# A change to a kernel

A Trainium2 kernel in Tile. Each change is traced through the code before it is run; then its result is given, and at the end why.

## The inputs

From the reference program:

~~~python
D_MODEL = 1024
BATCH = 1
SEQ = 512
DEPTH = 2
N_MEM = 256
N_A_LAYERS = DEPTH // 2
N_B_LAYERS = DEPTH - N_A_LAYERS
QBLOCK = 128
TOK_HEADS = 12
HEAD_DIM = 64
MEM_HEADS = 4
MEM_HEAD_DIM = 64
TOK_WIDTH = TOK_HEADS * HEAD_DIM
MEM_WIDTH = MEM_HEADS * MEM_HEAD_DIM
MIX_WIDTH = TOK_WIDTH + MEM_WIDTH
MLA_Q_RANK = 256
MLA_KV_RANK = 128
MLA_NOPE = 64
MLA_ROPE = 32
MLA_V = HEAD_DIM
ROPE_THETA = 10000.0
MLA_IN = MLA_Q_RANK + MLA_KV_RANK + MLA_ROPE + MEM_WIDTH
NSA_GROUPS = 2
NSA_HPG = TOK_HEADS // NSA_GROUPS
NSA_BRANCHES = 3
CMP_LEN = 32
CMP_STRIDE = 16
CMP_HIDDEN = 256
SEL_LEN = 64
SEL_TOPK = 16
WINDOW = 512
NSA_IN = TOK_WIDTH + TOK_HEADS * NSA_BRANCHES + MEM_WIDTH
NSA_KV = NSA_BRANCHES * 2 * NSA_GROUPS * HEAD_DIM
D_FF = 2816
DN_ALPHA = (2 * DEPTH) ** 0.25
DN_BETA = (8 * DEPTH) ** -0.25
LN_EPS = 1e-5
RMS_EPS = 1e-6
NEG = -1e30
FORCE_BONUS = 1e4
kernel_name = "yoco_mla_nsa_macaron_deepnorm_mem"
_drawn_inputs = setup_inputs
def setup_inputs(seed: int = 0) -> dict:
    key = jax.random.key(seed)
    ks = jax.random.split(key, 20)
    def nrm(k, shape, fan_in, gain=1.0):
        return jax.random.normal(k, shape, jnp.float32) * (gain * fan_in ** -0.5)
    def gain(k, shape):
        return 1.0 + 0.02 * jax.random.normal(k, shape, jnp.float32)
    return {
        "x": jax.random.normal(ks[0], (BATCH, SEQ, D_MODEL), jnp.float32),
        "mem": jax.random.normal(ks[1], (BATCH, N_MEM, D_MODEL), jnp.float32),
        "ln_g": gain(ks[2], (DEPTH, 3, D_MODEL)),
        "ln_b": 0.02 * jax.random.normal(ks[3], (DEPTH, 3, D_MODEL), jnp.float32),
        "ffn_w_gu": nrm(ks[4], (DEPTH, 2, D_MODEL, 2 * D_FF), D_MODEL),
        "ffn_w_down": nrm(ks[5], (DEPTH, 2, D_FF, D_MODEL), D_FF, DN_BETA),
        "w_mem_kv": nrm(ks[6], (DEPTH, D_MODEL, 2 * MEM_WIDTH), D_MODEL),
        "w_out": nrm(ks[7], (DEPTH, MIX_WIDTH, D_MODEL), MIX_WIDTH, DN_BETA),
        "mla_w_in": nrm(ks[8], (N_A_LAYERS, D_MODEL, MLA_IN), D_MODEL),
        "mla_q_norm_g": gain(ks[9], (N_A_LAYERS, MLA_Q_RANK)),
        "mla_kv_norm_g": gain(ks[10], (N_A_LAYERS, MLA_KV_RANK)),
        "mla_w_uq": nrm(ks[11], (N_A_LAYERS, MLA_Q_RANK, TOK_HEADS * (MLA_NOPE + MLA_ROPE)), MLA_Q_RANK),
        "mla_w_ukv": nrm(ks[12], (N_A_LAYERS, MLA_KV_RANK, TOK_HEADS * (MLA_NOPE + MLA_V)), MLA_KV_RANK),
        "nsa_w_in": nrm(ks[13], (N_B_LAYERS, D_MODEL, NSA_IN), D_MODEL),
        "nsa_w_kv": nrm(ks[14], (D_MODEL, NSA_KV), D_MODEL),
        "cmp_pos": 0.1 * jax.random.normal(ks[15], (2, CMP_LEN, HEAD_DIM), jnp.float32),
        "cmp_w1": nrm(ks[16], (2, CMP_LEN * HEAD_DIM, CMP_HIDDEN), CMP_LEN * HEAD_DIM),
        "cmp_b1": 0.02 * jax.random.normal(ks[17], (2, CMP_HIDDEN), jnp.float32),
        "cmp_w2": nrm(ks[18], (2, CMP_HIDDEN, HEAD_DIM), CMP_HIDDEN),
    }
def setup_inputs(seed=0):
    import zlib
    import numpy as np
    out = dict(_drawn_inputs(seed))
    spreads = {}
    factors = {'mla_q_norm_g': 8.0,
     'mla_kv_norm_g': 8.0,
     'cmp_pos': 5.886,
     'cmp_b1': 28.247,
     'mem': 3.036,
     'w_mem_kv': 2.87}
    for name, (base, spread) in spreads.items():
        noise = np.random.default_rng([zlib.crc32(name.encode()), seed]).standard_normal(out[name].shape)
        drawn = base * np.exp(spread * noise) if base else spread * noise
        out[name] = __import__('jax').numpy.asarray(drawn.astype(out[name].dtype))
    for name, factor in factors.items():
        out[name] = (out[name] * factor).astype(out[name].dtype)
    return out
~~~

## The kernel

This version passes the check below. Parts that the changes do not touch are left out, as marked.

~~~python
import math
from contextlib import ExitStack
import numpy as np
import concourse.bass as bass
import concourse.tile as tile
from concourse import mybir
from concourse._compat import with_exitstack
F32 = mybir.dt.float32
F32R = mybir.dt.float32r
BF16 = mybir.dt.bfloat16
AF = mybir.ActivationFunctionType
ALU = mybir.AluOpType
AX = mybir.AxisListType
PSUM = bass.MemoryType.PSUM
P = 128
T = 512
D = 1024
NT = 4
NKT = 8
NFF = 22
HEADS = 12
NPAIR = 6
ALPHA = 4.0 ** 0.25
LN_EPS = 1e-5
# ... lines 25 to 31 stand in the diff
def _unit_order():
    order = []
    def ffn(l, f, s):
        for m0, n in GROUPS:
            for m in range(m0, m0 + n):
                for g in range(2):
                    order.append(("gu", (l, f, m, g), 1024, s))
# ... lines 39 to 73 left out
def tile_trunk(ctx: ExitStack, tc, a: dict, out):
    nc = tc.nc
    order = _unit_order()
    const = ctx.enter_context(tc.tile_pool(name="const", bufs=1))
# ... lines 78 to 81 left out
    class W:
        pos = 0
# ... lines 84 to 89 left out
    def prep():
# ... lines 91 to 104 left out
        eng = nc.gpsimd if W.scope is None else nc.vector
# ... lines 106 to 115 left out
    def ahead(look):
        while W.done < len(order) and W.done <= W.pos + look:
            s = order[W.done][3]
            if s is not None and s != W.scope and not (W.scope is None and W.early < 3):
                break
            if s is not None and W.scope is None:
                W.early += 1
            prep()
    def split(hi, lo, src, scale=None, eng=None):
        eng = eng or nc.vector
        if scale is None:
            nc.scalar.copy(hi, src)
            eng.tensor_tensor(lo, src, hi.bitcast(F32), op=ALU.subtract)
        else:
            nc.scalar.mul(hi, src, scale)
            nc.vector.scalar_tensor_tensor(lo, src, scale, hi.bitcast(F32),
                                           op0=ALU.mult, op1=ALU.subtract)
    def zero(t):
        nc.vector.memset(t.bitcast(F32), 0.0)
    cst = const.tile([P, 400], F32, name="cst")
# ... lines 136 to 149 stand in the diff
    class PS:
        pass
    def psum_pool(side, name):
        old = getattr(PS, side + "_st", None)
        if old is not None:
            old.close()
        st = ExitStack()
        pool = st.enter_context(tc.tile_pool(name=f"{name}_{side}", bufs=1, space=PSUM, side=side,
                                             reuse_waits="tile"))
        setattr(PS, side, pool)
        setattr(PS, side + "_st", st)
    def bank(i):
        i %= 8
        return (PS.left if i < 5 else PS.right).tile([P, 512], F32, tag=f"b{i}", name="bank")
    def stile():
# ... lines 165 to 174 stand in the diff
        return PS.right.tile([P, 512], F32, tag="o", name="o")
    def open_f(scope):
        F.st = ExitStack()
        F.xp = F.st.enter_context(tc.tile_pool(name=f"xp{scope}", bufs=1, reuse_waits="tile"))
        W.extra = F.st.enter_context(tc.tile_pool(name=f"wx{scope}", bufs=3, reuse_waits="tile"))
        F.sm = F.st.enter_context(tc.tile_pool(name=f"sm{scope}", bufs=2, reuse_waits="tile"))
        F.x = [F.xp.tile([P, D], F32, name=f"x{t}") for t in range(NT)]
# ... lines 182 to 188 left out
    def right_pool(name, bufs=1):
        st = ExitStack()
        pool = st.enter_context(tc.tile_pool(name=name, bufs=bufs, side="right", reuse_waits="tile"))
        return st, pool
    def load_gb(l, i):
        F.g = F.xp.tile([P, D], F32, tag="g", name="g")
        F.b = F.xp.tile([P, D], F32, tag="b", name="b")
# ... lines 196 to 198 left out
        F.xhi = F.xp.tile([P, NKT, T], F32R, tag="xhi", name="xhi")
        F.xlo = F.xp.tile([P, NKT, T], F32R, tag="xlo", name="xlo")
    def residual(t, ps, first, last):
        st = F.sm.tile([P, 4], F32, name="st") if last else None
# ... lines 203 to 208 left out
    def norm_tile(t, st, spill=None, final=False):
# ... lines 210 to 213 left out
        nc.scalar.activation(junk, x, AF.Square, bias=nmu, accum_out=ss)
        nc.vector.scalar_tensor_tensor(x, x, nmu, F.g, op0=ALU.add, op1=ALU.mult)
        nc.vector.tensor_scalar(ss, ss, 1.0 / D, LN_EPS, op0=ALU.mult, op1=ALU.add)
        nc.gpsimd.tensor_tensor(rstd, ss, mhalf[:, 0:1], op=ALU.pow)
        nc.vector.scalar_tensor_tensor(x, x, rstd, F.b, op0=ALU.mult, op1=ALU.add)
# ... lines 219 to 231 left out
    def mm3(ps, ahi, alo, bhi, blo, first, last):
        nc.tensor.matmul(ps, lhsT=ahi, rhs=bhi, start=first, stop=False)
        nc.tensor.matmul(ps, lhsT=ahi, rhs=blo, start=False, stop=False)
        nc.tensor.matmul(ps, lhsT=alo, rhs=bhi, start=False, stop=last)
# ... lines 236 to 263 left out
    def ffn(l, f, i, halves, spill=None, final=False, mid=None, hook=None):
        hst, hp = right_pool(f"h{l}{f}")
        load_gb(l, i)
        for gi, (m0, n) in enumerate(GROUPS):
# ... lines 268 to 289 left out
            for j in range(j0, n):
                pp = []
# ... lines 292 to 297 left out
            last = gi == len(GROUPS) - 1
            if gi == 2 and mid is not None:
                mid()
            def on_tile(t, ps):
                st = residual(t, ps, gi == 0, last)
# ... lines 303 to 313 left out
        M.st, M.mp = right_pool("memp")
# ... lines 315 to 320 left out
    def memory_kv():
        mhi, mlo, mp = M.hi, M.lo, M.mp
        for l in range(2):
            kv = mp.tile([P, 1024], F32, name="kv", bufs=1)
# ... lines 325 to 332 left out
            for j in range(2):
                ps = bank(2 + j)
                js = slice(j * P, (j + 1) * P)
# ... lines 336 to 341 left out
        M.st.close()
    def flipped(pget, js, par, eng):
        tb = ttile()
        for c, (j, i) in enumerate(js):
            nc.tensor.transpose(tb[:, c * P:(c + 1) * P], pget(i, j), ident)
        n = len(js) * P
# ... lines 348 to 368 stand in the diff
        F.kv = kv = F.mp.tile([P, 1024], F32, tag="mx1", name="mkv")
        nc.sync.dma_start(kv, m_dram[l])
        F.qm = [mix_tile(5), mix_tile(4)]
        F.km = [mix_tile(3), mix_tile(2)]
        for pr in range(2):
            km = F.km[pr]
            nc.gpsimd.memset(km[0:64, :, 256:512].bitcast(F32), 0.0)
            nc.gpsimd.memset(km[64:128, :, 0:256].bitcast(F32), 0.0)
# ... lines 377 to 425 stand in the diff
            for g in list(live):
                try:
                    next(g)
                except StopIteration:
                    live.remove(g)
    def mla_in(cT):
        tst, tp = right_pool("mtmp", 2)
# ... lines 433 to 476 left out
    def mla_heads(cT):
        st = ExitStack()
        hp = st.enter_context(tc.tile_pool(name="mh", bufs=1, reuse_waits="tile"))
        F.pt = hp
# ... lines 481 to 487 left out
        uv, uk, uq, qts, pbuf = [], [], {}, {}, {}
        def vproj(t):
            if not uv:
                uv.append(unit("wuv", (), 2))
            whi, wlo = uv[0]
            q = slice(t * P, (t + 1) * P)
            for g in range(2):
                p = jtile()
                c = slice(g * 384, g * 384 + 384)
# ... lines 497 to 513 stand in the diff
                if not uk:
                    uk.append(unit("wuk", (), 1))
                p = jtile()
                c = slice(pr * P, (pr + 1) * P)
                mm3(p, uk[0][0][:, c], uk[0][1][:, c], cT[:, 0, 2, :], cT[:, 1, 2, :], True, True)
                for e in range(2):
                    r = slice(64 * e, 64 * e + 64)
                    k = kx[e][pr % 2]
                    split(k[r, 0, :], k[r, 1, :], p[r, :])
                if pr % 2 == 0:
                    uq[0] = unit("wuq", (pr // 2,), 1)
                yield
            p = jtile()
            for k in range(2):
                o = ((pr % 2) * 2 + par) * 256 + k * P
                mm3(p, uq[0][0][:, o:o + P], uq[0][1][:, o:o + P], cT[:, 0, k, :], cT[:, 1, k, :],
                    k == 0, k == 1)
# ... lines 531 to 552 stand in the diff
                q = slice(i * P, (i + 1) * P)
                n = (i + 1) * P
                nk = max(n, 256)
                po = pp[:, P_OFF[i]:P_OFF[i] + n]
                mm3(s[:, :nk], qt[:, 0, q], qt[:, 1, q], k[:, 0, :nk], k[:, 1, :nk], True, False)
# ... lines 558 to 585 stand in the diff
    def shared_pool():
        S.st = ExitStack()
        sp = S.st.enter_context(tc.tile_pool(name="shared", bufs=1, reuse_waits="tile"))
# ... lines 589 to 597 stand in the diff
        nc.scalar.copy(S.ko[0:64, 1, :], alk[0:64, :])
        pos = zp.tile([P, 2, 16], F32, name="pos")
        nc.gpsimd.dma_start(pos, a["cpos"])
        b1 = zp.tile([64, 2, 256], F32, name="b1")
        nc.gpsimd.dma_start(b1, a["cmp_b1"].to_broadcast([64, 2, 256]))
        ws = [unit("wkf", (i,), 4) for i in range(4)]
        ps = [bank(i) for i in range(4)]
# ... lines 605 to 608 left out
        for j in range(2):
# ... lines 610 to 615 left out
            for e in range(2):
# ... lines 617 to 620 left out
                nc.vector.tensor_tensor(zf[:, :, :, 0:31], win,
                                        pos[:, j, 8 * e:8 * e + 8, None, None].to_broadcast([P, 8, 2, 31]),
                                        op=ALU.add)
                zv = zh[:, :, 8 * e:8 * e + 8, :].rearrange("p s a (g n) -> p s a g n", g=2)
                split(zv[:, 0], zv[:, 1], zf)
# ... lines 626 to 636 stand in the diff
            q = slice(t * P, (t + 1) * P)
            for k in range(NKT):
                hi, lo = wv[k // 4]
                c = slice(k % 4 * 256, k % 4 * 256 + 256)
                mm3(p[:, 0:256], F.xhi[:, k, q], F.xlo[:, k, q], hi[:, c], lo[:, c], k == 0, k == NKT - 1)
            nc.scalar.copy(S.v[:, t], p[:, 0:256].rearrange("p (r d) -> p r d", r=2))
        for j in range(2):
# ... lines 644 to 666 left out
            p = bank(4 + j)
            for k in range(2):
                w = slice(k * P, (k + 1) * P)
                if j == 0:
                    mm3(p[:, 0:64], hi[:, w], lo[:, w], hT[:, 0, k, :], hT[:, 1, k, :], k == 0, k == 1)
# ... lines 672 to 685 stand in the diff
        def gates_qmem(t):
            ps = bank(t)
            q = slice(t * P, (t + 1) * P)
            for k in range(NKT):
                hi, lo = ws[k // 3]
# ... lines 691 to 697 stand in the diff
                nc.tensor.transpose(pt[:, b * P:(b + 1) * P], c[:, b * P:(b + 1) * P], ident)
# ... lines 699 to 705 stand in the diff
        for i in range(3):
# ... lines 707 to 848 stand in the diff
        m = F.mix[MIXORDER[k]]
        return m[:, 0, t * P:(t + 1) * P], m[:, 1, t * P:(t + 1) * P]
    def out_early(l):
        F.wo, F.acc = [], {t: pair(t) for t in range(2)}
        for k in range(NOUT):
            F.wo.append(unit("wo", (l, MIXORDER[k]), NOUT - 1 - k))
            for t in range(2):
                prod(F.acc[t], F.wo[k], out_lhs(k, t), k == 0, False)
                yield
    def out_proj(l):
# ... lines 859 to 865 left out
        def on_tile(t, ps):
            st = residual(t, ps, True, True)
# ... lines 868 to 875 left out
    sst, sp = right_pool("x0")
# ... lines 877 to 891 left out
    F.mix = {}
    mst, F.mp = right_pool("mix0")
# ... lines 894 to 911 left out
    zst.close()
    F.mix = {}
    mst, F.mp = right_pool("mix1")
# ... lines 915 to 926 stand in the diff
    out_proj(1)
    mst.close()
    ffn(1, 1, 2, True, final=True)
    close_f()
    S.st.close()
    PS.left_st.close()
    PS.right_st.close()
    assert W.pos == len(order)
def _slopes(n):
    def pow2(k):
        s = 2.0 ** (-8.0 / k)
        return [s ** (i + 1) for i in range(k)]
    c = 2 ** math.floor(math.log2(n))
    return np.asarray(pow2(c) + pow2(2 * c)[0::2][:n - c], np.float32)
def _round12(v):
    m, e = np.frexp(np.asarray(v, np.float64))
    return np.ldexp(np.round(m * 4096.0) / 4096.0, e)
def _constants():
    f = np.float32
    c = {}
    cst = np.zeros((P, 400), f)
# ... lines 948 to 957 stand in the diff
    freq = (f(10000.0) ** (-np.arange(16, dtype=f) / f(16))).astype(f)
    ang = (np.arange(T, dtype=f)[:, None] * freq[None, :]).astype(f)
    co, si = np.cos(ang.astype(np.float64)), np.sin(ang.astype(np.float64))
    rope = np.zeros((P, 2, NT, 32), f)
    ct = np.concatenate([co, co], 1).reshape(NT, P, 32).transpose(1, 0, 2)
    sn = np.concatenate([-si, si], 1).reshape(NT, P, 32).transpose(1, 0, 2)
    rope[:, 0], rope[:, 1] = ct, sn
    c["rope"] = rope
    sc = 96.0 ** -0.5
    cs = np.zeros((P, 2, T), f)
    cosr = np.concatenate([co, co], 1).T * sc
    sinr = np.concatenate([-si, si], 1).T * sc
    cs[0:64, 0] = sc
    cs[64:96, 0], cs[96:128, 0] = cosr, sinr
    cs[0:32, 1], cs[32:64, 1] = cosr, sinr
# ... lines 973 to 982 stand in the diff
        for r in range(4):
            alk[base + r] = pos - (128 * r + 64)
        alk[base + 4:base + 6] = 1.0
        alk[base + 6:base + 12] = alk[base:base + 6]
# ... lines 987 to 1004 stand in the diff
    o = {}
    x = g["x"][0]
    o["x"] = x.reshape(NT, P, D)
    o["xT"] = x.T.reshape(2, 4, P, 2, 256).transpose(3, 0, 2, 1, 4)
    o["memT"] = g["mem"][0].T.reshape(NKT, P, 256).transpose(1, 0, 2)
# ... lines 1010 to 1030 left out
    nope, x1, x2 = wq[..., 0:64], wq[..., 64:80], wq[..., 80:96]
# ... lines 1032 to 1041 left out
    kv = g["nsa_w_kv"].reshape(8, P, 3, 2, P)
# ... lines 1043 to 1066 left out
~~~

## The check

Each version is built for the chip and then run in the instruction-level simulator with its race detector on. The run must end, and the outputs must be finite and agree with the reference within bounds. A version can fail by a data race, a semaphore race, a deadlock, NaN or inf, wrong values, a read of memory that it has not written, or a refusal by the build. The simulator fills memory that was never written with NaN and refuses most reads of bytes that still belong to an earlier tile. Tile gives a tile its slot at its first write; tiles of one tag take their slots in the order in which the code first writes them, while other ready work may be reordered; a deadlock over slots is found when the kernel is built.

## Change 1, to the kernel above

~~~diff
--- before.py
+++ after.py
@@ -25,7 +25,7 @@
 RMS_EPS = 1e-6
 NEG = -1e30
 GROUPS = ((0, 6), (6, 6), (12, 4), (16, 6))
-NKEY = 32 + 1024
+NKEY = 1024
 MIXORDER = (6, 7, 0, 1, 2, 3, 4, 5)
 P_OFF = (0, 128, 384, 768)
 GELU_C = math.sqrt(2.0 / math.pi)
@@ -136,14 +136,12 @@
     nc.gpsimd.dma_start(cst, a["cst"])
     ident = cst[:, 0:128]
     valid = cst[:, 384:385]
-    cbf = const.tile([P, 512], BF16, name="cbf")
+    cbf = const.tile([P, 384], BF16, name="cbf")
     nc.vector.tensor_copy(cbf[:, 0:256], cst[:, 0:256])
     nc.vector.tensor_copy(cbf[:, 256:384], cst[:, 128:256])
-    nc.vector.tensor_copy(cbf[:, 384:512], cst[:, 256:384])
     identb = cbf[:, 0:128]
     maskb = cbf[:, 128:256]
     maskb2 = cbf[:, 128:384]
-    cmaskb = cbf[:, 384:512]
     mhalf = cst[:, 385:387]
     class F:
         pass
@@ -165,10 +163,10 @@
         return PS.left.tile([P, 512], F32, tag="s", name="s", bufs=3)
     def jtile():
         return PS.left.tile([P, 512], F32, tag="j", name="j", bufs=2)
-    def s3tile():
-        return PS.left.tile([P, 1536], F32, tag="s3", name="s3")
     def s2tile():
-        return PS.left.tile([P, 1024], F32, tag="s2", name="s2")
+        return PS.left.tile([P, 1024], F32, tag="s2", name="s2", bufs=2)
+    def s1tile():
+        return PS.left.tile([P, 512], F32, tag="s1", name="s1")
     def ttile():
         return PS.right.tile([P, 512], F32, tag="t", name="tb", bufs=2)
     def otile():
@@ -348,21 +346,26 @@
         pt = F.pt.tile([P, T], F32, tag=f"pt{par}", name="pt", bufs=2)
         (nc.scalar.copy if eng else nc.vector.tensor_copy)(pt[:, :n], tb[:, :n])
         return pt
-    def causal_values(pget, v, first, last, fine, acts):
-        groups = (([(0, 0), (0, 1), (0, 2), (0, 3)], ((0, 0, 512, 0),)),
-                  ([(1, 1), (1, 2), (1, 3)], ((1, 0, 384, 128),)),
-                  ([(2, 2), (2, 3), (3, 3)], ((2, 0, 256, 256), (3, 256, 384, 384))))
-        for g, (js, segs) in enumerate(groups):
-            pts = []
-            for e in range(2):
-                pts.append(flipped(lambda i, j: pget(e, i, j), js, e, acts[g][e]))
-                if fine and not e:
-                    yield
-            yield
-            for j, c0, c1, q0 in segs:
-                for e in range(2):
-                    nc.tensor.matmul(F.o[64 * e:64 * e + 64, q0:512], lhsT=v(e, j), rhs=pts[e][:, c0:c1],
-                                     start=first and j == 0, stop=last and j == 3)
+    GROUPS_J = (([(0, 0), (0, 1), (0, 2), (0, 3)], ((0, 0, 512, 0),)),
+                ([(1, 1), (1, 2), (1, 3)], ((1, 0, 384, 128),)),
+                ([(2, 2), (2, 3), (3, 3)], ((2, 0, 256, 256), (3, 256, 384, 384))))
+    def causal_values(schedule, branches, pget, v, last, eng):
+        groups = [(r, js, segs) for r in range(branches) for js, segs in GROUPS_J]
+        pts = {}
+        for n, part in enumerate(schedule):
+            if n:
+                yield
+            for word in part.split():
+                g = int(word[1:])
+                r, js, segs = groups[g]
+                if word[0] in "ab":
+                    e = "ab".index(word[0])
+                    pts[g, e] = flipped(lambda i, j: pget(e, r, i, j), js, e, eng(g, e))
+                    continue
+                for j, c0, c1, q0 in segs:
+                    for e in range(2):
+                        nc.tensor.matmul(F.o[64 * e:64 * e + 64, q0:512], lhsT=v(e, r, j), rhs=pts[g, e][:, c0:c1],
+                                         start=r == 0 and j == 0, stop=last and r == branches - 1 and j == 3)
     def mix_tile(k):
         return F.mp.tile([P, 2, T], F32R, tag=f"mx{k}", name="mix")
     def memory_operands(l):
@@ -377,49 +380,62 @@
             for r, c in ((0, 0), (64, 256)):
                 split(km[r:r + 64, 0, c:c + 256], km[r:r + 64, 1, c:c + 256],
                       kv[r:r + 64, pr * 256:pr * 256 + 256])
-    def memory_scores(u, pp, nm, rs, stile):
-        pr, par = divmod(u, 2)
-        c = slice(par * 256, par * 256 + 256)
-        for g in stile():
-            s, i0, n = g
-            for i in range(i0, i0 + n):
-                q = slice(i * P, (i + 1) * P)
-                mm3(s[:, (i - i0) * 256:(i - i0 + 1) * 256], F.qm[pr][:, 0, q], F.qm[pr][:, 1, q],
-                    F.km[pr][:, 0, c], F.km[pr][:, 1, c], True, True)
-            sv = s[:, 0:n * 256].rearrange("p (i m) -> p i m", m=256)
-            nc.vector.tensor_reduce(nm[:, i0:i0 + n], sv, axis=AX.X, op=ALU.max, negate=True)
-            for i in range(i0, i0 + n):
-                nc.scalar.activation(pp[:, i * 256:(i + 1) * 256], sv[:, i - i0, :], AF.Exp,
-                                     bias=nm[:, i:i + 1], accum_out=rs[:, i:i + 1])
+    def memory_scores(tile):
+        F.pm = []
+        for u in range(4):
+            pr, par = divmod(u, 2)
+            c = slice(par * 256, par * 256 + 256)
+            pp = F.mp.tile([P, NT, 256], F32, tag=("mx6", "mx7", "mx0", "mx3")[u], name="pm")
+            nm = F.mp.tile([P, NT], F32, tag="nm", name="nm", bufs=2)
+            rs = F.mp.tile([P, NT], F32, tag="rs", name="rs", bufs=2)
+            for g in range(2):
+                s = tile(2 * u + g)
+                g2 = slice(2 * g, 2 * g + 2)
+                for i in range(2):
+                    q = slice((2 * g + i) * P, (2 * g + i + 1) * P)
+                    mm3(s[:, i * 256:(i + 1) * 256], F.qm[pr][:, 0, q], F.qm[pr][:, 1, q],
+                        F.km[pr][:, 0, c], F.km[pr][:, 1, c], True, True)
+                sv = s.rearrange("p (i m) -> p i m", m=256)
+                nc.vector.tensor_reduce(nm[:, g2], sv, axis=AX.X, op=ALU.max, negate=True)
+                for i in range(2):
+                    t = 2 * g + i
+                    nc.scalar.activation(pp[:, t], sv[:, i], AF.Exp, bias=nm[:, t:t + 1], accum_out=rs[:, t:t + 1])
+                if not g:
+                    yield
+            nc.vector.reciprocal(rs, rs)
+            nc.gpsimd.tensor_tensor(pp, pp, rs[:, :, None].to_broadcast([P, NT, 256]), op=ALU.mult)
+            F.pm.append(pp)
             yield
-        nc.vector.reciprocal(rs[:, 0:NT], rs[:, 0:NT])
-        pv = pp[:, 0:1024].rearrange("p (i m) -> p i m", m=256)
-        nc.gpsimd.tensor_tensor(pv, pv, rs[:, 0:NT, None].to_broadcast([P, NT, 256]), op=ALU.mult)
-    def memory_values(pr, pps):
-        F.o = otile()
-        for j in range(2):
-            pts = []
-            for e in range(2):
-                pts.append(flipped(lambda i, j: pps[e][:, i * 256 + j * P:i * 256 + (j + 1) * P],
-                                   [(j, i) for i in range(NT)], e, e))
+    def memory_values():
+        for pr in range(2):
+            F.o = otile()
+            for j in range(2):
+                pts = []
+                for e in range(2):
+                    pts.append(flipped(lambda i, j: F.pm[2 * pr + e][:, i, j * P:(j + 1) * P],
+                                       [(j, i) for i in range(NT)], e, e))
                 yield
-            for e in range(2):
-                c = 512 + j * 256 + (2 * pr + e) * 64
-                nc.tensor.matmul(F.o[64 * e:64 * e + 64, :], lhsT=F.kv[:, c:c + 64], rhs=pts[e],
-                                 start=j == 0, stop=j == 1)
-        put_mix(6 + pr)
+                for e in range(2):
+                    c = 512 + j * 256 + (2 * pr + e) * 64
+                    nc.tensor.matmul(F.o[64 * e:64 * e + 64, :], lhsT=F.kv[:, c:c + 64], rhs=pts[e],
+                                     start=j == 0, stop=j == 1)
+            put_mix(6 + pr)
     def put_mix(k):
         m = mix_tile(k)
         F.mix[k] = m
         split(m[:, 0, :], m[:, 1, :], F.o)
-    def pipeline(stage0, stage1, stage2, tail):
-        n = 2 + NPAIR
-        for k in range(n + 1):
-            gens = [st(v) for st, v in ((stage1, k), (stage2, k - 1)) if 0 <= v < n] + [stage0(k)]
-            if k == n:
-                psum_pool("left", "out")
-                gens.append(tail())
-            run_all(*gens)
+    def paced(n, gen):
+        for _ in range(n):
+            next(gen, None)
+            yield
+        for _ in gen:
+            pass
+    def pipeline(scores, others, values, tail):
+        for _ in scores:
+            next(others, None)
+            next(values, None)
+        psum_pool("left", "out")
+        run_all(values, tail, others)
     def run_all(*gens):
         live = list(gens)
         while live:
@@ -497,17 +513,19 @@
                 mm3(p[:, 0:384], cT[:, 0, 2, q], cT[:, 1, 2, q], whi[:, c], wlo[:, c], True, True)
                 (nc.vector.tensor_copy if g else nc.scalar.copy)(va[:, t, c], p[:, 0:384])
                 yield
-        def stage0(k):
-            if k == 0:
-                for t in range(NT):
-                    yield from vproj(t)
-            elif k < 2 + NPAIR:
-                for e in range(2):
-                    if k < 1 + NPAIR:
-                        yield from project(2 * (k - 1) + e)
-            else:
-                ahead(2)
-                yield
+        def others():
+            for t in range(NT):
+                yield from vproj(t)
+                if t > 1:
+                    yield from project(t - 2)
+            for u in range(2, HEADS):
+                if u % 2 == 0:
+                    yield
+                    yield
+                yield from project(u)
+                if u % 2:
+                    yield
+                    yield
         def project(u):
             pr, par = divmod(u, 2)
             if par == 0:
@@ -531,22 +549,16 @@
             f = hp.tile([P, T], F32, tag="f", name="f", bufs=2)
             qt = hp.tile([P, 2, T], F32R, tag="qt", name="qt", bufs=4)
             nc.vector.tensor_tensor(f, p, cs[:, par, :], op=ALU.mult)
-            split(qt[:, 0, :], qt[:, 1, :], f, eng=nc.gpsimd)
+            split(qt[:, 0, :], qt[:, 1, :], f, eng=nc.vector if u < 2 else nc.gpsimd)
             qts[u] = qt
             yield
-        def stage1(pr):
-            for u in (2 * pr, 2 * pr + 1):
-                yield from head(u)
         def head(u):
             nm = hp.tile([P, NT], F32, tag="nm", name="nm", bufs=3)
             rs = hp.tile([P, NT], F32, tag="rs", name="rs", bufs=3)
-            pp = hp.tile([P, 1280], F32, tag="p", name="pp", bufs=4)
+            pp = hp.tile([P, 1280], F32, tag="p", name="pp", bufs=5)
             pbuf[u] = pp
-            if u < 4:
-                yield from memory_scores(u, pp, nm, rs, lambda: ((stile(), i, 2) for i in (0, 2)))
-                return
-            pr, par = divmod(u - 4, 2)
-            qt = qts.pop(u - 4)
+            pr, par = divmod(u, 2)
+            qt = qts.pop(u)
             k = kx[par][pr % 2]
             for i in (3, 2, 1, 0):
                 s = stile()
@@ -558,28 +570,34 @@
                 nc.tensor.matmul(s[:, i * P:n], lhsT=identb, rhs=maskb, start=False, stop=True)
                 nc.vector.tensor_reduce(nm[:, i:i + 1], s[:, :n], axis=AX.X, op=ALU.max, negate=True)
                 nc.scalar.activation(po, s[:, :n], AF.Exp, bias=nm[:, i:i + 1], accum_out=rs[:, i:i + 1])
+                if i in (2, 0):
+                    nc.vector.tensor_scalar(rs[:, i:i + 2], rs[:, i:i + 2], 1e-30, None, op0=ALU.max)
+                    nc.vector.reciprocal(rs[:, i:i + 2], rs[:, i:i + 2])
+                    for t in (i, i + 1):
+                        po = pp[:, P_OFF[t]:P_OFF[t] + (t + 1) * P]
+                        nc.gpsimd.tensor_tensor(po, po, rs[:, t:t + 1].to_broadcast([P, (t + 1) * P]), op=ALU.mult)
                 yield
-            nc.vector.tensor_scalar(rs, rs, 1e-30, None, op0=ALU.max)
-            nc.vector.reciprocal(rs, rs)
-            for i in (0, 1, 2, 3):
-                po = pp[:, P_OFF[i]:P_OFF[i] + (i + 1) * P]
-                nc.gpsimd.tensor_tensor(po, po, rs[:, i:i + 1].to_broadcast([P, (i + 1) * P]), op=ALU.mult)
-        def stage2(pr):
+        def values(pr):
             pps = [pbuf.pop(2 * pr), pbuf.pop(2 * pr + 1)]
-            yield
-            yield
-            if pr < 2:
-                yield from memory_values(pr, pps)
-                return
-            pr -= 2
             F.o = otile()
-            def pget(e, i, j):
+            def pget(e, r, i, j):
                 return pps[e][:, P_OFF[i] + j * P:P_OFF[i] + (j + 1) * P]
-            def v(e, j):
+            def v(e, r, j):
                 return va[:, j, (2 * pr + e) * 64:(2 * pr + e) * 64 + 64]
-            yield from causal_values(pget, v, True, True, True, ((1, 0), (1, 0), (1, 0)))
+            yield from causal_values(SCHED, 1, pget, v, True, lambda g, e: (g + e) % 2)
             put_mix(pr)
-        pipeline(stage0, stage1, stage2, lambda: out_early(0))
+        SCHED = ("a0", "b0", "", "x0 a1", "b1", "x1 a2", "b2", "", "x2")
+        def scores():
+            yield from memory_scores(lambda n: stile())
+            for u in range(HEADS):
+                yield from head(u)
+        def all_values():
+            for _ in range(6):
+                yield
+            yield from paced(12, memory_values())
+            for pr in range(NPAIR):
+                yield from values(pr)
+        pipeline(scores(), others(), all_values(), out_early(0))
         st.close()
     class S:
         pass
@@ -589,9 +607,11 @@
         S.ke = sp.tile([P, 2, NKEY], F32R, name="ke")
         S.ko = sp.tile([P, 2, NKEY], F32R, name="ko")
         S.v = sp.tile([P, NT, 2, P], F32, name="sv")
-        S.vc = sp.tile([P, 2, P], F32R, name="svc")
+        S.kc = sp.tile([P, 2, 2, P], F32R, name="skc")
+        S.vc = sp.tile([P, 2, P], F32, name="svc")
     def shared_kv(zp):
-        nc.gpsimd.memset(S.vc.bitcast(F32), 0.0)
+        nc.gpsimd.memset(S.kc.bitcast(F32), 0.0)
+        nc.gpsimd.memset(S.vc, 0.0)
         alk = zp.tile([P, NKEY], F32, tag="z2", name="alk")
         nc.gpsimd.dma_start(alk, a["alk"])
         nc.scalar.copy(S.ke[64:128, 1, :], alk[64:128, :])
@@ -626,11 +646,11 @@
             zz.append(zh)
         for r in range(2):
             for t, rows in ((S.ke, slice(0, 64)), (S.ko, slice(64, 128))):
-                kv = t[rows, :, 32:NKEY].rearrange("p s (b r k) -> p s r b k", r=2, k=P)
+                kv = t[rows].rearrange("p s (b r k) -> p s r b k", r=2, k=P)
                 src = ps[2 + r][rows, :].rearrange("p (b k) -> p b k", k=P)
                 split(kv[:, 0, r], kv[:, 1, r], src)
-        nc.sync.dma_start(S.ke[64:128, 0, 32:].bitcast(F32), S.ke[0:64, 0, 32:].bitcast(F32))
-        nc.sync.dma_start(S.ko[0:64, 0, 32:].bitcast(F32), S.ko[64:128, 0, 32:].bitcast(F32))
+        nc.sync.dma_start(S.ke[64:128, 0].bitcast(F32), S.ke[0:64, 0].bitcast(F32))
+        nc.sync.dma_start(S.ko[0:64, 0].bitcast(F32), S.ko[64:128, 0].bitcast(F32))
         wv = [unit("wvv", (i,), 4) for i in range(2)]
         for t in range(NT):
             p = bank(4 + t)
@@ -672,14 +692,51 @@
                 else:
                     mm3(p[0:64, 0:128], hT[:, 0, k, :], hT[:, 1, k, :], hi[:, w], lo[:, w], k == 0, k == 1)
             if j == 0:
-                split(S.ke[0:64, 0, 0:32], S.ke[0:64, 1, 0:32], p[0:64, 0:32])
-                split(S.ko[64:128, 0, 0:32], S.ko[64:128, 1, 0:32], p[64:128, 32:64])
-                nc.sync.dma_start(S.ke[64:128, 0, 0:32].bitcast(F32), S.ke[0:64, 0, 0:32].bitcast(F32))
-                nc.sync.dma_start(S.ko[0:64, 0, 0:32].bitcast(F32), S.ko[64:128, 0, 0:32].bitcast(F32))
+                for v in range(2):
+                    for e in range(2):
+                        r, c, n = slice(64 * e, 64 * e + 64), slice(64 * v + 32 * e, 64 * v + 32 * e + 32), 32 * e
+                        split(S.kc[r, v, 0, c], S.kc[r, v, 1, c], p[r, n:n + 32])
             else:
-                split(S.vc[0:32, 0, 0:64], S.vc[0:32, 1, 0:64], p[0:32, 0:64])
-                split(S.vc[32:64, 0, 64:128], S.vc[32:64, 1, 64:128], p[32:64, 64:128])
-    def nsa_in(gt, qf):
+                for v in range(2):
+                    for e in range(2):
+                        r, c = 64 * v + 32 * e, slice(64 * e, 64 * e + 64)
+                        nc.scalar.copy(S.vc[r:r + 32, v, c], p[32 * e:32 * e + 32, c])
+    def query(pr, qf, qx):
+        q = qf[:, pr].bitcast(F32)
+        for e in range(2):
+            qt = qx[e].bitcast(F32)
+            r, o = (slice(64 * e, 64 * e + 64), slice(64 - 64 * e, 128 - 64 * e))
+            n = 64 if pr < 2 else 12
+            nc.gpsimd.dma_start(qx[e][o.start:o.start + n, 1, :], a["alq"][pr + 6 * e, 0:n])
+            nc.sync.dma_start(qt[r, :, :], q[r, 0:1, :].to_broadcast([64, 2, T]))
+            nc.sync.dma_start(qt[o, 0, :], q[r, 1, :])
+    def block_scores(g, qf, ps, pool, tag, bufs=1):
+        for v in range(2):
+            mm3(ps, S.kc[:, v, 0], S.kc[:, v, 1], qf[:, 2 * g + v, 0], qf[:, 2 * g + v, 1], v == 0, v == 1)
+        ct = pool.tile([P, T], F32, tag=tag, name="ct", bufs=bufs)
+        nc.scalar.copy(ct, ps)
+        return ct
+    def block_softmax(g, ct, gt, pc, tb, pool, tag, tp, bufs=1):
+        al = pool.tile([P, T], F32, tag=tag, name="al", bufs=bufs)
+        nc.sync.dma_start(al, a["alc"][g])
+        for i in range(NT):
+            nc.tensor.transpose(tb[:, i * P:(i + 1) * P], ct[:, i * P:(i + 1) * P], ident)
+        sc = pc[:, g].rearrange("p t s n -> p (t s) n")
+        m = tp.tile([P, 16], F32, name="m")
+        r = tp.tile([P, NT, 2, 2], F32, name="r")
+        nc.vector.tensor_tensor(pc[:, g].rearrange("p t s n -> p (t s n)"), tb, al, op=ALU.add)
+        nc.vector.tensor_reduce(m, sc, axis=AX.X, op=ALU.max, negate=True)
+        nc.vector.tensor_tensor(sc, sc, m[:, :, None].to_broadcast([P, 16, 32]), op=ALU.add)
+        nc.scalar.activation(pc[:, g], pc[:, g], AF.Exp)
+        rf = r.rearrange("p t v e -> p (t v e)")
+        nc.vector.tensor_reduce(rf, sc, axis=AX.X, op=ALU.add)
+        gv = gt.rearrange("p t (e h b) -> p t h e b", e=2, h=NPAIR)[:, :, 2 * g:2 * g + 2, :, 0]
+        nc.vector.tensor_scalar(rf, rf, 1e-30, None, op0=ALU.max)
+        nc.vector.tensor_tensor(r, r, gv, op=ALU.mult)
+        nc.vector.reciprocal(rf, rf)
+        nc.vector.tensor_scalar(rf[:, 0:4], rf[:, 0:4], valid, None, op0=ALU.mult)
+        nc.vector.tensor_tensor(sc, sc, rf[:, :, None].to_broadcast([P, 16, 32]), op=ALU.mult)
+    def nsa_in(gt, qf, pc):
         tst, tp = right_pool("ntmp", 2)
         ws = [unit("wgq", (i,), 5 - i) for i in range(3)]
         wq = [unit("wq", (i,), 2 - i) for i in range(3)]
@@ -691,7 +748,7 @@
                 c = slice(k % 3 * 292, k % 3 * 292 + 292)
                 mm3(ps[:, 0:292], F.xhi[:, k, q], F.xlo[:, k, q], hi[:, c], lo[:, c], k == 0, k == NKT - 1)
             nc.scalar.activation(gt[:, t, :], ps[:, 0:36], AF.Exp, scale=-1.0)
-            c = tp.tile([P, 256], F32, name="c")
+            c = F.xp.tile([P, 256], F32, tag=("g", "b")[t % 2], name="c")
             nc.scalar.copy(c, ps[:, 36:292])
             pt = bank(4 + t)
             for b in range(2):
@@ -699,7 +756,7 @@
             for b in range(2):
                 split(F.qm[b][:, 0, q], F.qm[b][:, 1, q], pt[:, b * P:(b + 1) * P], scale=0.125)
         def q_out(i, p):
-            nc.scalar.mul(qf[:, i, :], p, 0.125)
+            split(qf[:, i, 0, :], qf[:, i, 1, :], p, scale=0.125)
         gates_qmem(0)
         gates_qmem(1)
         pq = [bank(i) for i in (0, 1, 4)]
@@ -707,142 +764,110 @@
             feature_major(wq[i], pq[i], 0, 256)
         gates_qmem(2)
         gates_qmem(3)
+        nc.vector.tensor_scalar(gt, gt, 1.0, None, op0=ALU.add)
+        scores = memory_scores(lambda n: bank(5 + n % 3))
         for i in range(3):
             feature_major(wq[i], pq[i], 256, 512)
             q_out(i, pq[i])
+            next(scores)
+            next(scores)
         for i in range(3, NPAIR):
             p = bank(i - 1)
             feature_major(unit("wq", (i,), 2), p, 0, T)
             q_out(i, p)
-        nc.vector.tensor_scalar(gt, gt, 1.0, None, op0=ALU.add)
+            if i == 3:
+                for _ in scores:
+                    pass
+                F.qx = [[mix_tile(5), mix_tile(4)]]
+                query(0, qf, F.qx[0])
+            else:
+                block_softmax(i - 4, ct, gt, pc, bank(6), F.xp, f"x{i - 2}", tp)
+            if i < 5:
+                ct = block_scores(i - 3, qf, bank(5), F.xp, "g")
         tst.close()
-    def nsa_heads(gt, qf):
+    def nsa_heads(gt, qf, pc):
         st = ExitStack()
         hp = st.enter_context(tc.tile_pool(name="nh", bufs=1, reuse_waits="tile"))
         F.pt = hp
-        qx = [[hp.tile([P, 2, T], F32R, name=f"q{e}{i}") for i in range(2)] for e in ("e", "o")]
-        ptc = hp.tile([P, 2, T], F32R, name="ptc")
-        ali = hp.tile([72, 2, T], F32R, name="ali")
-        alf = hp.tile([72, 2, T], F32, tag="p", name="alf", bufs=4)
-        nc.sync.dma_start(alf, a["alq"])
-        nc.scalar.copy(ali, alf)
-        pbuf, cbuf = {}, {}
-        for k in range(2):
-            nc.gpsimd.memset(qx[0][k][64:128, 1].bitcast(F32), 0.0)
-            nc.gpsimd.memset(qx[1][k][0:64, 1].bitcast(F32), 0.0)
-        def stage0(k):
-            if k < 2:
-                query(k)
-            elif 3 <= k < 1 + NPAIR:
-                query(k - 1)
-            elif k == 2 + NPAIR:
-                ahead(2)
-            if k == 1:
-                nc.gpsimd.memset(ptc[64:128].bitcast(F32), 0.0)
-            yield
-        def query(pr):
-            qh = hp.tile([P, T], F32R, tag="qh", name="qh", bufs=2)
-            ql = hp.tile([P, T], F32R, tag="ql", name="ql", bufs=2)
-            split(qh, ql, qf[:, pr, :], eng=nc.gpsimd)
-            for e in range(2):
-                qt = qx[e][pr % 2].bitcast(F32)
-                r, o = (slice(64 * e, 64 * e + 64), slice(64 - 64 * e, 128 - 64 * e))
-                nc.sync.dma_start(qt[r, 0, :], qh[r].bitcast(F32))
-                nc.sync.dma_start(qt[r, 1, :], qh[r].bitcast(F32))
-                nc.sync.dma_start(qt[o, 0, :], ql[r].bitcast(F32))
-                r0, hh = 64 - 64 * e, (pr + 6 * e) * 6
-                for i in range(2):
-                    nc.sync.dma_start(qt[r0 + 6 * i:r0 + 6 * i + 6, 1, :], ali[hh:hh + 6, i, :].bitcast(F32))
-        def stage1(pr):
-            for u in (2 * pr, 2 * pr + 1):
-                yield from head(u)
+        F.qx.append([hp.tile([P, 2, T], F32R, name=f"q{e}") for e in ("e", "o")])
+        ptc = hp.tile([P, 3, T], F32, name="ptc")
+        pbuf = {}
+        def others():
+            for pr in range(1, NPAIR):
+                query(pr, qf, F.qx[pr % 2])
+                for _ in range(8):
+                    yield
+        def blocks(g):
+            tb = ttile()
+            for i in range(NT):
+                nc.tensor.transpose(tb[:, i * P:(i + 1) * P], pc[:, g, i].rearrange("p s n -> p (s n)"), ident)
+            nc.scalar.copy(ptc[:, g], tb)
         def weigh(rs, gi):
             nc.vector.scalar_tensor_tensor(rs, rs, 1e-30, gi, op0=ALU.max, op1=ALU.mult)
             nc.vector.reciprocal(rs, rs)
         def head(u):
-            nm = hp.tile([P, NT, 3], F32, tag="nm", name="nm", bufs=3)
-            rs = hp.tile([P, NT, 3], F32, tag="rs", name="rs", bufs=3)
-            pp = hp.tile([P, 2560], F32, tag="p", name="pp", bufs=4)
+            nm = hp.tile([P, NT, 2], F32, tag="nm", name="nm", bufs=3)
+            rs = hp.tile([P, NT, 2], F32, tag="rs", name="rs", bufs=3)
+            pp = hp.tile([P, 2560], F32, tag="p", name="pp", bufs=5)
             pbuf[u] = pp
-            if u < 4:
-                nv, rv = (x.rearrange("p i b -> p (i b)") for x in (nm, rs))
-                s = s2tile() if u % 2 else s3tile()
-                yield from memory_scores(u, pp, nv, rv, lambda: ((s, 0, 4),))
-                return
-            pr, par = divmod(u - 4, 2)
+            pr, par = divmod(u, 2)
             h = pr + 6 * par
-            if par == 0:
-                cbuf[pr] = hp.tile([P, NT, 64], F32, tag="pc", name="pc", bufs=2)
-            qt = qx[par][pr % 2]
+            qt = F.qx[pr % 2][par]
             kt = (S.ke, S.ko)[par]
-            pc = cbuf[pr][:, :, par * 32:par * 32 + 32]
-            for i in (3, 2, 0, 1):
-                s = s3tile() if i in (3, 0) else s2tile()
+            for i in (3, 2, 1, 0):
+                s = s1tile() if i == 1 else s2tile()
                 q = slice(i * P, (i + 1) * P)
-                cm = cmaskb[:, i * 32:(i + 1) * 32]
-                for b in range(3):
-                    c0 = 0 if b == 0 else 288 + (b - 1) * 512
-                    c1 = min(288 + b * 512, 288 + i * 256)
-                    if c1 <= c0:
-                        continue
-                    so = s[:, 224 + c0:224 + c1]
-                    diag = 288 + (i - 1) * 256
-                    here = c0 <= diag < c1 or (i == 0)
-                    nc.tensor.matmul(so, lhsT=qt[:, 0, q], rhs=kt[:, 0, c0:c1], start=True, stop=False)
-                    nc.tensor.matmul(so, lhsT=qt[:, 1, q], rhs=kt[:, 1, c0:c1], start=False,
-                                     stop=not (here or b == 0))
-                    if b == 0:
-                        nc.tensor.matmul(s[:, 224:256], lhsT=identb, rhs=cm, start=False, stop=i > 0)
-                        if i == 0:
-                            nc.tensor.matmul(s[:, 256:512], lhsT=identb, rhs=maskb2, start=False, stop=True)
-                    elif here:
-                        nc.tensor.matmul(s[:, 256 + i * 256:512 + i * 256], lhsT=identb, rhs=maskb2,
-                                         start=False, stop=True)
                 n = (i + 1) * P
-                sv = s[:, 256:512 + i * 256].rearrange("p (b r k) -> p r b k", r=2, k=P)
+                for c0 in range(0, 2 * n, 512):
+                    c1 = min(c0 + 512, 2 * n)
+                    for x in range(2):
+                        nc.tensor.matmul(s[:, c0:c1], lhsT=qt[:, x, q], rhs=kt[:, x, c0:c1],
+                                         start=x == 0, stop=x == 1 and c1 < 2 * n)
+                nc.tensor.matmul(s[:, 2 * n - 256:2 * n], lhsT=identb, rhs=maskb2, start=False, stop=True)
+                sv = s[:, 0:2 * n].rearrange("p (b r k) -> p r b k", r=2, k=P)
                 po = pp[:, 2 * P_OFF[i]:2 * P_OFF[i] + 2 * n].rearrange("p (r b k) -> p r b k", r=2, k=P)
-                nc.vector.tensor_reduce(nm[:, i, 0:1], s[:, 224:256], axis=AX.X, op=ALU.max, negate=True)
-                nc.vector.tensor_reduce(nm[:, i, 1:3], sv, axis=AX.XY, op=ALU.max, negate=True)
-                nc.vector.tensor_scalar(pc[:, i, :], s[:, 224:256], nm[:, i, 0:1], None, op0=ALU.add)
+                nc.vector.tensor_reduce(nm[:, i], sv, axis=AX.XY, op=ALU.max, negate=True)
                 for r in range(2):
                     nc.scalar.activation(po[:, r], sv[:, r], AF.Exp,
-                                         bias=nm[:, i, 1 + r:2 + r], accum_out=rs[:, i, 1 + r:2 + r])
-                if i in (2, 1):
-                    weigh(rs[:, i // 2 * 2:i // 2 * 2 + 2, 1:3], gt[:, i // 2 * 2:i // 2 * 2 + 2, 3 * h + 1:3 * h + 3])
+                                         bias=nm[:, i, r:r + 1], accum_out=rs[:, i, r:r + 1])
+                if i in (2, 0):
+                    weigh(rs[:, i // 2 * 2:i // 2 * 2 + 2], gt[:, i // 2 * 2:i // 2 * 2 + 2, 3 * h + 1:3 * h + 3])
                     for ii in (i // 2 * 2, i // 2 * 2 + 1):
                         n = (ii + 1) * P
                         po = pp[:, 2 * P_OFF[ii]:2 * P_OFF[ii] + 2 * n].rearrange("p (r k) -> p r k", r=2)
-                        nc.gpsimd.tensor_tensor(po, po, rs[:, ii, 1:3, None].to_broadcast([P, 2, n]), op=ALU.mult)
+                        nc.gpsimd.tensor_tensor(po, po, rs[:, ii, :, None].to_broadcast([P, 2, n]), op=ALU.mult)
                 yield
-            nc.scalar.activation(pc, pc, AF.Exp)
-            nc.vector.tensor_reduce(rs[:, :, 0], pc, axis=AX.X, op=ALU.add)
-            weigh(rs[:, :, 0], gt[:, :, 3 * h])
-            nc.vector.tensor_scalar(rs[:, 0, 0:1], rs[:, 0, 0:1], valid, None, op0=ALU.mult)
-            nc.vector.tensor_tensor(pc, pc, rs[:, :, 0:1].to_broadcast([P, NT, 32]), op=ALU.mult)
-        def stage2(pr):
+        def values(pr):
             pps = [pbuf.pop(2 * pr), pbuf.pop(2 * pr + 1)]
-            yield
-            yield
-            if pr < 2:
-                yield from memory_values(pr, pps)
-                return
-            pr -= 2
             F.o = otile()
-            for r in range(2):
-                def pget(e, i, j):
-                    o = 2 * P_OFF[i] + r * (i + 1) * P + j * P
-                    return pps[e][:, o:o + P]
-                def v(e, j):
-                    return S.v[:, j, r, 64 * e:64 * e + 64]
-                yield from causal_values(pget, v, r == 0, False, False, ((1, 0), (1, 0), (1, 0)))
-            tb = ttile()
-            pc = cbuf.pop(pr)
-            for i in range(NT):
-                nc.tensor.transpose(tb[0:64, i * P:(i + 1) * P], pc[:, i, :], ident)
-            split(ptc[0:64, 0, :], ptc[0:64, 1, :], tb[0:64, :])
-            mm3(F.o, S.vc[:, 0, :], S.vc[:, 1, :], ptc[:, 0, :], ptc[:, 1, :], False, True)
+            def pget(e, r, i, j):
+                o = 2 * P_OFF[i] + r * (i + 1) * P + j * P
+                return pps[e][:, o:o + P]
+            def v(e, r, j):
+                return S.v[:, j, r, 64 * e:64 * e + 64]
+            yield from causal_values(SCHED, 2, pget, v, False, lambda g, e: (g + e) % 2)
+            nc.tensor.matmul(F.o, lhsT=S.vc[:, pr % 2], rhs=ptc[:, pr // 2], start=False, stop=True)
             put_mix(pr)
-        pipeline(stage0, stage1, stage2, lambda: out_early(1))
+        SCHED = ("a0 b0", "a1 x0", "b1 a2", "x1 b2", "x2 a3 b3", "a4 x3", "b4 a5", "x4 b5", "x5")
+        def first():
+            yield from memory_values()
+            for g in range(2):
+                blocks(g)
+                yield
+        def scores():
+            for u in range(HEADS):
+                yield from head(u)
+        def all_values():
+            yield from paced(10, first())
+            for pr in range(NPAIR):
+                if pr == 1:
+                    ct = block_scores(2, qf, ttile(), hp, "ct")
+                elif pr == 2:
+                    block_softmax(2, ct, gt, pc, ttile(), hp, "al", hp)
+                elif pr == 3:
+                    blocks(2)
+                yield from values(pr)
+        pipeline(scores(), others(), all_values(), out_early(1))
         st.close()
     NOUT = 3
     def out_lhs(k, t):
@@ -915,12 +940,13 @@
     memory_operands(1)
     ast, ap = right_pool("ain1")
     gt = ap.tile([P, NT, 36], F32, name="gt")
-    qf = ap.tile([P, NPAIR, T], F32, name="qf")
-    nsa_in(gt, qf)
+    qf = ap.tile([P, NPAIR, 2, T], F32R, name="qf")
+    pc = ap.tile([P, 3, NT, 4, 32], F32, name="pc")
+    nsa_in(gt, qf, pc)
     close_f()
     for side in ("left", "right"):
         psum_pool(side, "h1")
-    nsa_heads(gt, qf)
+    nsa_heads(gt, qf, pc)
     psum_pool("right", "f2")
     ast.close()
     open_f(2)
@@ -948,10 +974,6 @@
     cst[:, 0:128] = np.eye(P)
     i = np.arange(P)
     cst[:, 128:256] = np.where(i[None, :] <= i[:, None], 0.0, NEG)
-    n = np.arange(32)
-    for t in range(NT):
-        ok = (16 * n[None, :] + 31 <= 128 * t + i[:, None]) & (n[None, :] < 31)
-        cst[:, 256 + 32 * t:288 + 32 * t] = np.where(ok, 0.0, NEG)
     cst[:, 384] = (i >= 31)
     cst[:, 385:387] = -0.5
     c["cst"] = cst
@@ -973,10 +995,9 @@
     cs[64:128, 1] = sc
     c["cs"] = cs
     pos = np.zeros(NKEY)
-    pos[0:31] = 16 * np.arange(31) + 15.5
     for j in range(NT):
         for r in range(2):
-            o = 32 + 256 * j + 128 * r
+            o = 256 * j + 128 * r
             pos[o:o + 128] = 128 * j + np.arange(128)
     alk = np.zeros((P, NKEY), f)
     for base in (0, 64):
@@ -987,18 +1008,23 @@
     c["alk"] = alk
     m = _slopes(HEADS).astype(np.float64)
     tq = np.arange(T)
-    alq = np.zeros((HEADS, 6, 2, T), f)
+    alq = np.zeros((HEADS, 64, T), f)
     for h in range(HEADS):
         mh = _round12(m[h])
         for r in range(4):
-            alq[h, r, 0] = np.where(tq // 128 == r, mh, 0.0)
-            alq[h, r, 1] = np.where(tq // 128 == r, m[h] - mh, 0.0)
+            alq[h, r] = np.where(tq // 128 == r, mh, 0.0)
+            alq[h, 6 + r] = np.where(tq // 128 == r, m[h] - mh, 0.0)
         v = -m[h] * (tq - (128 * (tq // 128) + 64.0))
         v1 = _round12(v)
         v2 = _round12(v - v1)
-        alq[h, 4, 0], alq[h, 4, 1] = v1, v2
-        alq[h, 5, 0] = _round12(v - v1 - v2)
-    c["alq"] = alq.reshape(72, 2, T)
+        alq[h, 4], alq[h, 10] = v1, v2
+        alq[h, 5] = _round12(v - v1 - v2)
+    n = np.arange(32, dtype=f)
+    dist = tq.astype(f)[:, None] - (n[None, :] * f(16.0) + f(15.5))
+    ok = (16 * n[None, :] + 31 <= tq[:, None]) & (n[None, :] < 31)
+    alc = np.where(ok[:, None, :], -_slopes(HEADS)[None, :, None] * dist[:, None, :], f(NEG)).astype(f)
+    c["alc"] = alc.reshape(NT, P, 2, 3, 2, 32).transpose(3, 1, 0, 4, 2, 5).reshape(3, P, T)
+    c["alq"] = alq
     return c
 def _layout(inp):
     g = {k: np.asarray(v) for k, v in inp.items()}
~~~

### Trace

**Step 1. Hunks in order.**
- `NKEY` drops from 1056 to 1024; `cbf` loses `cmaskb`.
- Left PSUM tags: `s3`/`s2` become `s2` (two banks, `bufs=2`) and `s1`.
- `causal_values` follows a word schedule over tags `pt0`/`pt1`.
- `memory_scores` puts `pm` in tags mx6, mx7, mx0, mx3; `memory_values` is one generator.
- `pipeline` becomes scores, others, values and tail.
- Layer 0: new `others`, `p` at 5 buffers, normalisation by halves.
- Shared: `S.kc` is new, `S.vc` becomes F32 with a block layout.
- New `query`, `block_scores`, `block_softmax`; `nsa_in` and `nsa_heads` rewritten; `qf` and `pc` in pool `ain1`; `alq`/`alc` constants.

**Step 2. PSUM banks.** Layer 0 left: `s` 3 + `j` 2 = 5. Layer 1 left: `s2` 2×2 + `s1` 1 = 5. Right: `t` 2 + `o` 1 = 3. The total is 8 in both layers.

**Step 3. Does `others` in layer 0 outlive the left pool and ask for `j` in the "out" pool?** Scores yield 8 (memory) + 12×4 = 56 times. `others`: vproj 8, `project(0)` 2, `project(1)` 1, then per later pair 2+2+1+2 = 7, five times: 46 in all. 46 < 56, so no `jtile` follows the pool change.

**Step 4. Is `qts[u]` there when `head(u)` pops it?** Head u starts at step 9+4u. `project(0)` sets its entry on call 8, before step 9. `project(1)` runs on call 11, before 13; `project(2)` on 15, before 17; `project(10)` on 43, before 49; `project(11)` on 44, before 53. With `bufs=4`, qt 11 takes the slot of qt 7, last read at step 40. `kx[.][0]` is rewritten for pair 2 on call 21, after heads 0 and 1 end at step 16; pair 5 writes on call 42, after heads 6 and 7 end at 40. Nothing is overwritten early.

**Step 5. Weights.** `vproj(3)` now comes after `unit("wuq", ...)` with look 1, so four units are wanted at once. A prefetch short of a slot waits for `vproj(3)`'s matmuls, which do not depend on that prefetch. The pool size is left out; the printed lines show no cycle. The request order wuv, wuk, wuq is kept.

**Step 6. Values in layer 0.** `memory_values` starts on call 7; pm[0] and pm[1] are appended at steps 2 and 4, pm[2] and pm[3] at 6 and 8, and pair 1 is reached on call 9. `values(0)` starts on call 19, after head 1 ends at 16; each pair takes 8 calls. pp[5] starts at step 29 on the slot of pp[0], last flipped (a2) on call 24. The halves `if i in (2, 0)` see rows 3 and 2, then 1 and 0, all accumulated.

**Step 7. Mix tags.** pm[3] takes mx3, which is km[0], last read by u=1. mx1 (kv) is finished before `put_mix(1)`. mx6 is rewritten after the flips of pm[0]. In layer 1 `F.qx[0]` takes mx5 and mx4 after `for _ in scores`, so `F.qm` is finished. `put_mix(4)` follows heads 8 and 9, the last readers of `F.qx[0]`. Every successor of a tag is written after its predecessor's last reader.

**Step 8. `query`.** Key rows are (hi, lo) on the head's own half, (hi, `alk`) on the other. The broadcast puts q hi in both columns of `qt[r]`, and q lo goes to `qt[o, 0]`. The products are hi·hi, hi·lo, lo·hi and alibi. `n = 64` for pairs 0 and 1 fills all rows of both buffers; pairs 2 to 5 rewrite 12, and rows 12 to 63 stay zero. The F32 to F32R transfer is on `nc.gpsimd`, and the Trainium skill's DMA page ties a casting DMA to that queue. The sync transfers bitcast both sides to F32. `query(2)` runs on call 9, after pair 0's reads end at step 8; `query(3)` on 17, after pair 1 ends at 16.

**Step 9. Bias rows.** `alq` rows 0-3 pair with `alk` 0-3, 4 and 5 with ones, 6-9 with the repeated positions, 10 with ones (v2), 11 zero. The sum is unchanged.

**Step 10. Block scores.** `S.kc[r, v, :, c]` uses rows 64e and columns 64v+32e from `p[r, 32e:32e+32]`, matching the old group choice; gpsimd zeroes the rest first. The two v passes yield row 64v+32e+n for pair 2g+v. `alc` is transposed to (g, token, tile, v, e, n) with head 6e+2g+v: it matches. g=0 reads qf 0,1 at i=3; g=1 reads 2,3 at i=4; g=2 comes in `nsa_heads`.

**Step 11. Block softmax.** Fully masked rows reduce to exp(0), stay finite, and are zeroed by `valid` on `rf[:, 0:4]`, which is tile 0. `gv` is [P,4,2,2], three free dimensions. The gate gets its +1 before any use. Vector operations have one PSUM input. Does `ct` in tag "g" overwrite itself? `block_softmax(0)` is written before `block_scores(1)`, so it does not. Tags x2 and x3 reuse F.x, whose spill lines are left out; the later reopening by `open_f(2)` creates fresh tiles.

**Step 12. Block values.** `ptc` row 32s+n with s=2v+e meets `S.vc[64v+32e+n, v]`; other rows are zero. The copy moves 32 partitions between quadrant starts; all starts are multiples of 32. The final matmul is F32 by F32 with `start=False` after both halves' starts. `blocks(2)` precedes `values(3)`, while g=2 is first needed by pair 4.

**Step 13. Layer 1 schedule.** `values(0)` starts on call 11, after head 1 ends at 8. pp[5] starts at step 21; a5 on pp[0] is on call 17. For `pt0`, a2 follows x0, a3 follows x1, a4 follows x2, a5 follows x3; b likewise. `F.o` is replaced after `put_mix`.

**Step 14. Score banks.** i=3: ranges 0-512 (stopped at x=1) and 512-1024, mask on 768-1024. i=1: 0-512 in `s1`, mask 256-512. i=0: mask 0-256. Every column read was written and each bank is opened by one start.

**Step 15. SBUF space.** `p` +10 KiB, `qf` +12, `pc` +6, `kc` +2, `ptc` +2, `ct`/`al` +4; removed are about 8 (q tiles), 8 (`qh`/`ql`), 4 (`ali`) and 2 (old `pc`). Net is about +14 KiB. The weight pools are left out, so no total can be formed.

**Step 16. Weighing.** No printed line breaks an order, a shape or a value. The riskiest new access is `F.qx[0]` on mx5/mx4, closed by `for _ in scores` before it and by `values(4)` following heads 8 and 9. What remains is space and the casting DMA. The forecast is a pass.

Verdict before the run: it passes the check (chance of passing: 77 in 100).

### Result

The version passed the check.

## Why change 1 passed

A near version was refused by the build:

~~~text
ValueError: only gpsimd can initiate dmas that cast (dtypes that differ, or float32r to float32r), but attempted to cast in_=AP(tensor=DRamTensorHandle(name='in_alq', shape=VecI64([12, 64, 512]), dtype=dt.float32r, base_partition=0, manual_sbuf_range=None, manual_base_name=None, donated_from=None), offset=0, ap=[[512, 64], [1, 512]], const_val=None, runtime_checks=(), dep_tracking_offset=None) to out=AP(tensor=Tile(name='qe0_10769', shape=VecI64([128, 2, 512]), dtype=dt.float32r, base_partition=0, manual_sbuf_range=None, manual_base_name=None, donated_from=None), offset=66048, ap=[[1024, 64], [1, 512]], const_val=None, runtime_checks=(), dep_tracking_offset=None)
[cut]
~~~

From that version to this one (the hunks that bear on the fault; 4 others are left out):

~~~diff
--- before.py
+++ after.py
@@ -702,4 +702,13 @@
                         r, c = 64 * v + 32 * e, slice(64 * e, 64 * e + 64)
                         nc.scalar.copy(S.vc[r:r + 32, v, c], p[32 * e:32 * e + 32, c])
+    def query(pr, qf, qx):
+        q = qf[:, pr].bitcast(F32)
+        for e in range(2):
+            qt = qx[e].bitcast(F32)
+            r, o = (slice(64 * e, 64 * e + 64), slice(64 - 64 * e, 128 - 64 * e))
+            n = 64 if pr < 2 else 12
+            nc.gpsimd.dma_start(qx[e][o.start:o.start + n, 1, :], a["alq"][pr + 6 * e, 0:n])
+            nc.sync.dma_start(qt[r, :, :], q[r, 0:1, :].to_broadcast([64, 2, T]))
+            nc.sync.dma_start(qt[o, 0, :], q[r, 1, :])
     def block_scores(g, qf, ps, pool, tag, bufs=1):
         for v in range(2):
@@ -779,28 +790,17 @@
         hp = st.enter_context(tc.tile_pool(name="nh", bufs=1, reuse_waits="tile"))
         F.pt = hp
-        qx = [[hp.tile([P, 2, T], F32R, name=f"q{e}{i}") for e in ("e", "o")] for i in range(2)]
+        F.qx.append([hp.tile([P, 2, T], F32R, name=f"q{e}") for e in ("e", "o")])
         ptc = hp.tile([P, 3, T], F32, name="ptc")
         pbuf = {}
         def others():
             for pr in range(1, NPAIR):
-                query(pr)
+                query(pr, qf, F.qx[pr % 2])
                 for _ in range(8):
                     yield
-        def blocks():
-            for g in range(3):
-                tb = ttile()
-                for i in range(NT):
-                    nc.tensor.transpose(tb[:, i * P:(i + 1) * P], pc[:, g, i].rearrange("p s n -> p (s n)"), ident)
-                nc.scalar.copy(ptc[:, g], tb)
-                yield
-        def query(pr):
-            q = qf[:, pr].bitcast(F32)
-            for e in range(2):
-                qt = qx[pr % 2][e].bitcast(F32)
-                r, o = (slice(64 * e, 64 * e + 64), slice(64 - 64 * e, 128 - 64 * e))
-                n = 64 if pr < 2 else 12
-                nc.sync.dma_start(qx[pr % 2][e][o.start:o.start + n, 1, :], a["alq"][pr + 6 * e, 0:n].bitcast(F32R))
-                nc.sync.dma_start(qt[r, :, :], q[r, 0:1, :].to_broadcast([64, 2, T]))
-                nc.sync.dma_start(qt[o, 0, :], q[r, 1, :])
+        def blocks(g):
+            tb = ttile()
+            for i in range(NT):
+                nc.tensor.transpose(tb[:, i * P:(i + 1) * P], pc[:, g, i].rearrange("p s n -> p (s n)"), ident)
+            nc.scalar.copy(ptc[:, g], tb)
         def weigh(rs, gi):
             nc.vector.scalar_tensor_tensor(rs, rs, 1e-30, gi, op0=ALU.max, op1=ALU.mult)
~~~

The place where it could most easily break is the alibi load in `query`. The tile `qx[e]` is declared F32R and `a["alq"]` is an F32 DRAM tensor, so this transfer casts. The line that keeps it legal is `nc.gpsimd.dma_start(qx[e][o.start:o.start + n, 1, :], a["alq"][pr + 6 * e, 0:n])`.

The near version issued the same rows with `nc.sync.dma_start(...)` and gave the source `.bitcast(F32R)`, so that both sides read float32r. The message names `in_alq` and tile `qe0_10769`. It states the rule: "only gpsimd can initiate dmas that cast (dtypes that differ, or float32r to float32r)". Making the dtypes equal therefore did not help. The Trainium skill's DMA page agrees: a float32r destination always casts, and casting belongs to GpSimd.

The two remaining `nc.sync` transfers in `query` are legal because `q` and `qt` are both bitcast to F32.

The early `query(0, qf, F.qx[0])` is safe because `for _ in scores` has exhausted the readers of `F.qm` in mx5 and mx4. `query(2)` comes on call 9, after pair 0's reads end at step 8. No run shows what a different order would do (not run).

The trace in hindsight. The forecast was right. Step 8 decided it: it put the F32 to F32R transfer on `nc.gpsimd`, which is the difference that removes the refusal. The sync transfers on F32 views stand in both versions. Step 7 closed the reuse of mx5 and mx4.

Recounted and confirmed: 46 calls against 56, head starts at 9+4u, `a2` on call 24, `a5` on call 17 against `pp[5]` at step 21, and 36 KiB added less 22 removed.

Step 5 (weight slots), step 11 (spill lines of F.x) and step 15 (space total) rested on left-out lines. The pass settles these doubts for the build and the simulator; nothing was run on a chip.

To carry over. When a change loads constants by DMA straight into an F32R tile, check the issuing engine and the dtype of both sides: a float32r destination needs gpsimd even from a float32r view.
